# A change to a kernel

A Trainium2 kernel in Tile. Each change is traced through the code before it is run; then its result is given, and at the end why.

## The inputs

From the reference program:

~~~python
D_MODEL = 1024
BATCH = 1
SEQ = 256
DEPTH = 2
CTX_LEN = 256
GRID_W = 64
HEAD_DIM = 64
MIX_W = D_MODEL
A_HEADS = D_MODEL // (4 * HEAD_DIM)
A_DK = HEAD_DIM // 2
A_DV = HEAD_DIM
A_W = A_HEADS * HEAD_DIM
B_HEADS = 3 * D_MODEL // (8 * HEAD_DIM)
B_KV_HEADS = 2
B_W = B_HEADS * HEAD_DIM
B_KV_W = B_KV_HEADS * HEAD_DIM
C_HEADS = 3 * D_MODEL // (8 * HEAD_DIM)
C_W = C_HEADS * HEAD_DIM
WIN_H = 8
WIN_W = 16
Q_BLOCK = 128
ROPE_THETA = 10000.0
EPS = 1e-6
SPLIT_SIZES = (A_W, A_W, A_W, A_W, B_W, B_KV_W, B_KV_W, B_W, C_W, C_W, C_W, C_W)
IN_W = sum(SPLIT_SIZES)
N_MIXERS = 2
RMS_EPS = 1e-6
LN_EPS = 1e-5
GMLP_EXPAND = 2
GMLP_WIDTH = GMLP_EXPAND * D_MODEL
GMLP_CHUNK = 128
GMLP_GROUPS = 8
GMLP_GROUP_WIDTH = GMLP_WIDTH // GMLP_GROUPS
HEADS_PER_GROUP = D_MODEL // HEAD_DIM
DILATED_GROUPS = ((128, 1), (512, 4), (2048, 16))
N_DIL_GROUPS = len(DILATED_GROUPS)
ATTN_WIDTH = HEADS_PER_GROUP * HEAD_DIM
ATTN_BLOCK = 128
N_A_LAYERS = (DEPTH + 1) // 2
def setup_inputs(seed=0):
    out = dict(first_inputs(seed))
    for name, value in second_inputs(seed + 1).items():
        if name != "x":
            out[name + "_2"] = value
    return out
def setup_inputs(seed=0):
    import zlib
    import numpy as np
    out = dict(_drawn_inputs(seed))
    spreads = {}
    factors = {'norm_g': 4.282,
     'b_ada': 4.317,
     'diff_q_norm': 8.0,
     'diff_k_norm': 8.0,
     'lambda_q1': 5.256,
     'lambda_k1': 7.892,
     'lambda_q2': 8.0,
     'lambda_k2': 8.0,
     'diff_subln': 6.096,
     'gqa_q_norm': 8.0,
     'gqa_k_norm': 8.0,
     'nat_q_norm': 8.0,
     'nat_k_norm': 8.0,
     'nat_rpb': 8.0,
     'a_ln_b_2': 30.265,
     'norm_post_2': 4.885,
     'a_ln_g_2': 8.0,
     'a_b_s_2': 4.253}
    for name, (base, spread) in spreads.items():
        noise = np.random.default_rng([zlib.crc32(name.encode()), seed]).standard_normal(out[name].shape)
        drawn = base * np.exp(spread * noise) if base else spread * noise
        out[name] = jnp.asarray(drawn.astype(out[name].dtype))
    for name, factor in factors.items():
        out[name] = (out[name] * factor).astype(out[name].dtype)
    return out
~~~

## The kernel

This version passes the check below. Parts that the changes do not touch are left out, as marked.

~~~python
import math
from contextlib import ExitStack
import numpy as np
import concourse.bass as bass
import concourse.tile as tile
from concourse import mybir
from concourse.masks import make_identity
from concourse._compat import with_exitstack
F32 = mybir.dt.float32
F32R = mybir.dt.float32r
F16 = mybir.dt.float16
BF16 = mybir.dt.bfloat16
AF = mybir.ActivationFunctionType
ALU = mybir.AluOpType
AX = mybir.AxisListType
PSUM = bass.MemoryType.PSUM
P = 128
D = 1024
KC = D // P
EPS = 1e-6
LN_EPS = 1e-5
NEG = -1.0e30
BANKS = {"pj": 3, "sc": 2, "tr": 2}
NW, NRAW, NEARLY = 8, 3, 12
PSCALE = 2.0**14
PLAIN = ("", "", "", "")
HALF = ("", "g", "", "g")
MOST = ("g", "g", "", "g")
KINDS = ("A", "A", "B", "B", "C", "C", "C")
YCOL = (0, 128, 256, 448, 640, 768, 896)
class Line:
    def __init__(self):
        self.t = 0.0
        self.tasks = []
        self.free = {}
    def add(self, gen, delay=0.0, after=()):
        task = {"gen": gen, "at": self.t + delay, "delay": delay, "after": list(after), "done": None}
        self.tasks.append(task)
        return task
    def spend(self, us):
        self.t += us
    def at(self, task):
        if any(d["done"] is None for d in task["after"]):
            return None
        return max([task["at"]] + [d["done"] + task["delay"] for d in task["after"]])
    def step(self, task):
        try:
            d = next(task["gen"])
            task["after"] = []
            task["at"] = self.t + d
        except StopIteration:
            task["done"] = self.t
            self.tasks.remove(task)
    def poll(self):
        while True:
            for task in self.tasks:
                at = self.at(task)
                if at is not None and at <= self.t:
                    break
            else:
                return
            self.step(task)
    def finish(self, *tasks):
        while [x for x in (tasks or self.tasks) if x["done"] is None]:
            at, _, task = min(
                (self.at(x), i, x) for i, x in enumerate(self.tasks) if self.at(x) is not None
            )
            self.t = max(self.t, at)
            self.step(task)
    def take(self, what, n, of):
        held = self.free.setdefault(what, [0.0] * of)
        held.sort()
        if held[n - 1] > self.t:
            return False
        held[:n] = [math.inf] * n
        return True
    def give(self, what, n, later=0.0):
        held = self.free[what]
        for _ in range(n):
            held[held.index(math.inf)] = self.t + later
@with_exitstack
def tile_kernel(ctx, tc, a, out):
    nc = tc.nc
    per = ctx.enter_context(tc.tile_pool(name="per", bufs=1))
    wpool = ctx.enter_context(tc.tile_pool(name="wpool", bufs=1))
    sm = ctx.enter_context(tc.tile_pool(name="sm", bufs=1))
    hpool = ctx.enter_context(tc.tile_pool(name="hpool", bufs=1))
    scr = ctx.enter_context(tc.tile_pool(name="scr", bufs=1))
    psum = ctx.enter_context(tc.tile_pool(name="psum", bufs=1, space=PSUM))
    ident = per.tile([P, P], F32, name="ident")
    make_identity(nc, ident)
    mhalf = per.tile([P, 8], F32, name="mhalf")
    nc.gpsimd.memset(mhalf, -0.5)
    xs = per.tile([P, 2, D], F32, name="xs")
    ccol = per.tile([P, KC, 2], F32, name="ccol")
    gcols = per.tile([P, 2, KC], F32, name="gcols")
    nc.sync.dma_start(ccol, a["ccol"])
    nc.sync.dma_start(gcols, a["gcols"])
    line = Line()
    def urgent(n):
        def deco(f):
            def g(*p, **k):
                with tc.high_priority(n):
                    return f(*p, **k)
            return g
        return deco
    stage = [wpool, NRAW]
    def load_raw(src, q):
        pool, n = stage
        raw = pool.tile([P, 2, 512], F32, tag="raw", bufs=n, name="raw")
        w = src.shape[2]
        nk = 1024 // w
        flat = raw.rearrange("p k c -> p (k c)").rearrange("p (k c) -> p k c", c=w)
        nc.sync.dma_start(flat, src[:, nk * q : nk * q + nk, :])
        return raw
    def load_piece(src, q, how=""):
        w = src.shape[2]
        nk = 1024 // w
        flat = lambda t: t.rearrange("p k c -> p (k c)").rearrange("p (k c) -> p k c", c=w)
        raw = load_raw(src, q)
        hi = wpool.tile([P, 2, 512], F32R, tag="whi", bufs=NW, name="whi")
        lo = wpool.tile([P, 2, 512], F32R, tag="wlo", bufs=NW, name="wlo")
# ... lines 123 to 132 left out
    def load_w(src, how=PLAIN):
        return [c for q in range(src.shape[2] // P) for c in load_piece(src, q, how[q])]
    def mm3(ps, act, tb, w, c0, c1, k0=0, first=True, last=True, ks=range(KC)):
# ... lines 136 to 147 left out
    def rstd_of(ss, n, scale, eps, tag):
        ms = sm.tile([P, 8], F32, tag=tag + "m", bufs=4, name="ms")
        nc.gpsimd.tensor_scalar(ms[:, :n], ss, scale, eps, ALU.mult, ALU.add)
        rs = sm.tile([P, 8], F32, tag=tag + "r", bufs=4, name="rs")
        nc.gpsimd.tensor_tensor(rs[:, :n], ms[:, :n], mhalf[:, :n], ALU.pow)
        return rs[:, :n]
    def s512(name):
        return scr.tile([P, 512], F32, tag="s512", bufs=3, name=name)
    def bank(tag, name, shape=(P, 512)):
        return psum.tile(list(shape), F32, tag=tag, bufs=BANKS[tag], name=name)
    po_bank = psum.tile([P, 2, 2, P], F32, name="po_bank")
    po_next = [0]
    def po_slot():
        po_next[0] ^= 1
        return po_bank[:, po_next[0]]
    def x_act():
        return tuple(hpool.tile([P, KC, 256], F32R, tag=f"hx{t}", name=f"hx{t}") for t in "hl")
    def row_rstd(x, vec=False):
        ss = sm.tile([P, 2], F32, tag="hss", bufs=4, name="hss")
        for hf in range(2):
            junk = scr.tile([P, 512], BF16, tag="sq", bufs=1, name="junk")
            xh = x[:, hf * 512 : (hf + 1) * 512]
            if vec:
                nc.vector.tensor_tensor_reduce(junk, xh, xh, 1.0, 0.0, ALU.mult, ALU.add, ss[:, hf : hf + 1])
            else:
                nc.scalar.activation(junk, xh, AF.Square, accum_out=ss[:, hf : hf + 1])
        sst = sm.tile([P, 1], F32, tag="hst", bufs=4, name="hst")
        nc.vector.tensor_tensor(sst, ss[:, 0:1], ss[:, 1:2], ALU.add)
        return rstd_of(sst, 1, 1.0 / D, EPS, "h")
# ... lines 177 to 180 left out
        ps = bank("tr", "hps", (P, 4, P))
# ... lines 182 to 209 left out
    def row_halves(t, src):
        nc.sync.dma_start(t, src.partition_broadcast(P))
        return [t[:, hf * 512 : (hf + 1) * 512] for hf in range(2)]
    def y_to_act(c, tb, act, scale):
        hi, lo = act
        n = len(c)
        ps = bank("tr", "yps", (P, 4, P))
        for i, (src, _) in enumerate(c):
            nc.tensor.transpose(ps[:, i, :], src, ident)
        c0 = c[0][1]
        t = slice(tb * P, (tb + 1) * P)
        nc.scalar.mul(hi[:, c0 : c0 + n, t], ps[:, :n, :], scale)
        nc.vector.scalar_tensor_tensor(
            lo[:, c0 : c0 + n, t], ps[:, :n, :], scale, hi[:, c0 : c0 + n, t].bitcast(F32), ALU.mult, ALU.subtract
        )
    def split_v(dst, src, wk, eng=nc.vector):
        w = src.shape[-1]
        of = lambda t: t.rearrange("p (n m d) -> p n m d", m=dst.shape[2], d=64)
        v1, v2, v3 = (dst[:, :, :, i, :] for i in range(3))
        nc.scalar.copy(v1, of(src))
        r1 = of(wk.tile([P, 256], F32, tag="vr", bufs=1, name="vr")[:, :w])
        eng.tensor_tensor(r1, of(src), v1, ALU.subtract)
        nc.gpsimd.tensor_copy(v2, r1)
        nc.gpsimd.tensor_tensor(v3, r1, v2, ALU.subtract)
    @urgent(400)
    def softmax_t(pss, n, nm, sign, z, wk):
        nch = n // P
        pe = wk.tile([P, n], F32, tag="pe", bufs=2, name="pe")
        zs = [z] + [small(1, "zp", 4) for _ in pss[1:]]
        c = 0
        for ps, zz in zip(pss, zs):
            w = ps.shape[-1]
            nc.scalar.activation(pe[:, c : c + w], ps, AF.Exp, bias=nm, scale=sign, accum_out=zz)
            c += w
        for zz in zs[1:]:
            nc.gpsimd.tensor_tensor(z, z, zz, ALU.add)
        pp = wk.tile([P, 2, n], F16, tag="pp", bufs=2, name="pp")
        nc.scalar.mul(pp[:, 0, :], pe, PSCALE)
        nc.vector.scalar_tensor_tensor(pp[:, 1, :], pe, PSCALE, pp[:, 0, :], ALU.mult, ALU.subtract)
        pt = wk.tile([P, 2, nch, P], F16, tag="pt", bufs=3, name="pt")
        nc.sync.dma_start_transpose(
            out=pt.rearrange("p a c q -> p (a c) q"), in_=pp.rearrange("p a n -> p (a n)")
        )
        return pt
    @urgent(40)
    def scores(units):
        for i in range(3):
            for o, q, k in units:
                nc.tensor.matmul(o, q[i == 2], k[i == 1], start=(i == 0), stop=(i == 2))
    @urgent(80)
    def pv(ps, pt, vs):
        n = len(vs)
        for i, v in enumerate(vs):
            v = v.rearrange("p t d -> p (t d)")
            nc.tensor.matmul(ps, pt[:, 0, i, :], v[:, 0:128], start=(i == 0), stop=False)
            nc.tensor.matmul(ps[:, 64:128], pt[:, 0, i, :], v[:, 128:192], start=False, stop=False)
            nc.tensor.matmul(ps, pt[:, 1, i, :], v[:, 0:128], start=False, stop=(i == n - 1))
    def small(w, tag, bufs=4):
        return sm.tile([P, w], F32, tag=tag, bufs=bufs, name=tag)
    def first_block():
        with ExitStack() as st:
            pool = lambda name, **k: st.enter_context(tc.tile_pool(name=name, **k))
# ... lines 272 to 274 left out
            x1d = dr.tile([2, P, D], F32, name="x1d")
            def act_tiles(strm):
                if strm == "x":
                    return x_act()
                return tuple(hp.tile([P, KC, 256], F32R, tag=f"h{strm}{t}", name=f"h{strm}{t}") for t in "hl")
            H = {"x": act_tiles("x"), "c": act_tiles("c")}
            yc = [hp.tile([P, D], F32, name=f"yc{tb}") for tb in range(2)]
            ytok = [xs[:, 0, :], xs[:, 1, :], yc[0], yc[1]]
            consts = {}
            bcol = tb_.tile([P, 2, 3, KC], F32, name="bcol")
            nc.sync.dma_start(bcol, a["bcol"])
            nc.gpsimd.tensor_scalar(bcol[:, :, 1, :], bcol[:, :, 1, :], 1.0, None, ALU.add)
            th = tb_.tile([P, KC, 2], F32, name="cth")
            nc.scalar.activation(th, ccol, AF.Tanh, scale=0.5)
            csil = tb_.tile([P, KC, 2], F32, name="csil")
            nc.vector.scalar_tensor_tensor(csil, th, 1.0, ccol, ALU.add, ALU.mult)
            nc.vector.tensor_scalar(csil, csil, 0.5, None, ALU.mult)
            cst = tb_.tile([P, KC, 32], F32, name="cst")
            nc.vector.memset(cst, 0.0)
            nc.vector.tensor_copy(cst[:, :, 0:2], csil)
            sel = tb_.tile([P, 2], F32, name="sel")
            nc.vector.tensor_reduce(
                sel, ident.rearrange("p (a b) -> p b a", a=4)[:, 0:2, :], AX.X, ALU.add
            )
            mcol = [tb_.tile([P, 3, 2, KC], F32, name=f"mcol{l}") for l in range(2)]
            def ada(l, s):
                ps = bank("sc" if l == 0 and s < 4 else "pj", "adaps")
                for q in range(4):
                    raw = load_raw(a["w_ada"][l, s], q)
                    for k in (2 * q, 2 * q + 1):
                        r = slice(32 * (k % 4), 32 * (k % 4) + 32)
                        nc.tensor.matmul(
                            ps[r, :], cst[:, k, :], raw[:, k % 2, :], start=(k < 4), stop=(k >= 4)
                        )
                rows = s512("rows")
                nc.scalar.copy(rows, ps)
                cps = bank("tr", "cps", (P, 4, 2))
                for j in range(4):
                    nc.tensor.matmul(cps[:, j, :], rows[:, j * P : (j + 1) * P], sel, start=True, stop=True)
                k = slice(4 * (s % 2), 4 * (s % 2) + 4)
                o = mcol[l][:, s // 2, :, k].rearrange("p i k -> p k i")
                nc.vector.tensor_tensor(
                    o, cps, bcol[:, l, s // 2, k].unsqueeze(2).to_broadcast([P, 4, 2]), ALU.add
                )
                if s // 2 == 1:
# ... lines 320 to 322 left out
            def h_halves(l, blks, rstds, hfs):
                for hf in hfs:
                    for blk in blks:
                        act, i = (H["x"], 0) if blk < 2 else (H["c"], 1)
                        make_h_half(
                            ytok[blk], rstds[blk], hf, slice((blk % 2) * P, (blk % 2) * P + P), act,
                            mcol[l][:, 1, i, :], mcol[l][:, 0, i, :],
                        )
# ... lines 331 to 345 left out
            def slab_state(l, s, kd):
                vw = 64 if kd == "B" else 128
                qk = [wk.tile([P, 4, 2, P], F32R, tag="qk" + t, bufs=2, name="qk") for t in "hl"]
                qx = None
                if kd == "B":
                    qx2 = wk.tile([P, 2, 4, P], F32R, tag="aux", bufs=1, name="qx")
                    qx = [qx2[:, i] for i in range(2)]
                vt = wk.tile([P, 4, vw // 64, 3, 64], BF16, tag="vt", bufs=2, name="vt")
                bias = None
                if kd == "C":
                    bias = wk.tile([P, 2, 2, 256], F32, tag="aux", bufs=1, name="rpb")
                    for hh in range(2):
                        for tb in range(2):
                            nc.sync.dma_start(bias[:, hh, tb, :], a["rpb"][l, 2 * (s - 4) + hh, tb])
                return qk, qx, vt, bias, {}
            def project(l, s, kd, S, blk, w, tabs, gtab, subt):
                qw = 192 if kd == "B" else 128
                vw = 64 if kd == "B" else 128
                gw = 192 if kd == "B" else 128
                d = 32 if kd == "A" else 64
                qk, qx, vt, bias, gates = S
                strm, tb = ("x", blk) if blk < 2 else ("c", blk - 2)
                full = strm == "x" or l == 0
                act = H[strm]
                ps = bank("pj", "pj")
                c0 = 0 if full else qw
                c1 = 512 if full else 256 + vw
                mm3(ps[:, : c1 - c0], act, tb, w, c0, c1)
                pj = wk.tile([P, 512], F32, tag="ev", bufs=4, name="ev")
# ... lines 375 to 377 left out
                sq = scr.tile([P, 256], F32, tag="sq", bufs=1, name="sq")
                nc.scalar.activation(sq[:, c0:256], ps[:, : 256 - c0], AF.Square)
                ss = small(8, "ss")
                nc.vector.tensor_reduce(
                    ss[:, :ng], sq[:, c0:256].rearrange("p (g d) -> p g d", d=d), AX.X, ALU.add
                )
                rs = rstd_of(ss[:, :ng], ng, 1.0 / d, EPS, "q")
                if full:
                    tg = wk.tile([P, 192], F32, tag="tg", bufs=1, name="tg")
                    nc.scalar.activation(tg[:, :gw], pj[:, cg : cg + gw], AF.Tanh, scale=0.5)
                    gt_ = wk.tile([P, 192], F32, tag=f"gate{blk}", bufs=2 if blk < 2 else 1, name="gate")
                    nc.vector.scalar_tensor_tensor(
                        gt_[:, :gw], tg[:, :gw], 1.0, pj[:, cg : cg + gw], ALU.add, ALU.mult
                    )
                    if kd == "A":
# ... lines 393 to 398 left out
                fin = wk.tile([P, 320], F32, tag="fin", bufs=2, name="fin")
                if strm == "x" and kd != "C":
                    t1 = wk.tile([P, 256], F32, tag="t1", bufs=1, name="t1")
                    t2 = wk.tile([P, 256], F32, tag="t2", bufs=1, name="t2")
# ... lines 403 to 407 left out
                    for i in range(2):
                        nc.vector.tensor_tensor(hv(fin, i), hv(t1, i), hv(t2, 1 - i), ALU.add)
                else:
                    times_tab(nc.vector, kd, fin, qn, gtab[kd], full)
                if kd == "B":
                    nc.gpsimd.tensor_copy(fin[:, 256:320], fin[:, 192:256])
                wins = (0, 192, 128) if kd == "B" else (0, 128)
                tp = bank("tr", "tp", (P, 4, P))
                b0 = 0 if full else 1
                for i, c in enumerate(wins):
                    if i == 1 or full:
                        nc.tensor.transpose(tp[:, i, :], fin[:, c : c + P], ident)
                parts = [(tp[:, b0:2, :], [t[:, blk, b0:2, :] for t in qk])]
                if kd == "B" and full:
                    parts.append((tp[:, 2, :], [t[:, blk, :] for t in qx]))
                for src, (hi, lo) in parts:
                    nc.scalar.copy(hi, src)
                    nc.vector.tensor_tensor(lo, src, hi.bitcast(F32), ALU.subtract)
            def attend(l, s, kd, S, blk, lam):
                d = 32 if kd == "A" else 64
                qk, qx, vt, bias, gates = S
                strm, tb = ("x", blk) if blk < 2 else ("c", blk - 2)
                kb0 = 0 if strm == "x" else 2
                nk = (4 - kb0) * P
                yt = ytok[blk]
                gate = gates[blk]
                if kd == "A":
                    prs = [[(64 * hh + 32 * m, qk, hh) for m in range(2)] for hh in range(2)]
                elif kd == "B":
                    prs = [[(0, qk, 0), (64, qk, 0)], [(0, qx, 0)]]
                else:
                    prs = [[(0, qk, 0), (64, qk, 1)]]
                for ip, pr in enumerate(prs):
                    n = len(pr)
                    us, scs = [], []
                    for r0, qt, vh in pr:
                        sc_ = bank("sc", "sc")
                        r = slice(r0, r0 + d)
                        us.append((
                            sc_[:, :nk],
                            [t[r, blk, 0, :] if qt is qk else t[r, blk, :] for t in qt],
                            [t[r, kb0:4, 1, :] for t in qk],
                        ))
                        scs.append(sc_)
                    scores(us)
                    po = po_slot()
                    z = small(2, "z", 6)
                    for i, (r0, qt, vh) in enumerate(pr):
                        ps = scs[i][:, :nk]
                        nm = small(1, "nm")
                        if kd == "C" and strm == "x":
                            m1, m2 = small(1, "m1"), small(1, "m2")
                            nc.vector.tensor_reduce(m1, ps[:, 256:], AX.X, ALU.max)
                            nc.vector.tensor_tensor_reduce(
                                ps[:, :256], ps[:, :256], bias[:, i, tb, :], 1.0, m1, ALU.add, ALU.max, m2
                            )
                            nc.vector.tensor_scalar(nm, m2, -1.0, None, ALU.mult)
                        else:
                            nc.vector.tensor_reduce(nm, ps, AX.X, ALU.max, negate=True)
                        pt = softmax_t([ps], nk, nm, 1.0, z[:, i : i + 1], wk)
                        pv(po[:, i, :], pt, [vt[:, kb, vh] for kb in range(kb0, 4)])
                    rz = small(2, "rz", 6)
                    nc.vector.reciprocal(rz[:, :n], z[:, :n])
                    ov = wk.tile([P, 2, 64], F32, tag="ov", bufs=2, name="ov")
                    nc.vector.tensor_reduce(
                        ov[:, :n, :], po[:, :n, :].rearrange("p m (t d) -> p m d t", t=2), AX.X, ALU.add
                    )
                    if kd == "A":
                        lr = small(1, "lr")
                        nc.gpsimd.tensor_tensor(lr, rz[:, 1:2], lam, ALU.mult)
                        nc.vector.tensor_scalar(ov[:, 1, :], ov[:, 1, :], lr, None, ALU.mult)
                        od = wk.tile([P, 64], F32, tag="od", bufs=2, name="od")
# ... lines 480 to 482 left out
                        oq = wk.tile([P, 64], F32, tag="oq", bufs=1, name="oq")
                        so = small(1, "so")
                        nc.scalar.activation(oq, od, AF.Square, scale=1.0 / PSCALE, accum_out=so)
                        ro = rstd_of(so, 1, 1.0 / 64, EPS, "o")
                        c = slice(64 * ip, 64 * ip + 64)
                        nc.vector.scalar_tensor_tensor(
                            yt[:, YCOL[s] + 64 * ip : YCOL[s] + 64 * ip + 64], od, ro, gate[:, c],
# ... lines 490 to 498 left out
            def h_all(l, blk):
                rs = {blk: row_rstd(ytok[blk])}
                h_halves(l, (blk,), rs, (0, 1))
            def y_out(ya, blk, cs_):
                yt = ytok[blk]
                y_to_act(
                    [(yt[:, c * P : (c + 1) * P], c) for c in cs_], blk % 2,
                    ya["x" if blk < 2 else "c"], 0.5 / PSCALE,
                )
            gd = [dr.tile([2, KC, P], F32, name=f"gd{l}") for l in range(2)]
            def gates_out(l):
                ps = bank("tr", "gps")
                nc.tensor.transpose(ps[0:16, 0:P], mcol[l][:, 2, :, :].rearrange("p i k -> p (i k)"), ident)
                g = s512("grow")[0:16, 0:P]
                nc.scalar.copy(g, ps[0:16, 0:P])
                nc.sync.dma_start(gd[l].rearrange("i k p -> (i k) p"), g)
            def gates_of(l, i):
                return row_halves(
                    scr.tile([P, D], F32, tag="rowb", bufs=1, name="gtb"), gd[l][i].rearrange("k p -> (k p)")
                )
            def residual(l, blk):
                if l == 0:
                    load_x((blk,))
                else:
                    nc.sync.dma_start(ytok[blk], x1d[blk])
            def out_proj(l, blk, ya, ws, gt):
                strm, tb = ("x", blk) if blk < 2 else ("c", blk - 2)
                for n in range(2):
                    c = slice(n * 512, (n + 1) * 512)
                    ps = bank("pj", "ops")
                    mm3(ps, ya[strm], tb, ws[n], 0, 512)
                    o = ytok[blk][:, c]
                    nc.vector.tensor_tensor(ps, ps, gt[n], ALU.mult)
                    nc.vector.tensor_tensor(o, o, ps, ALU.add)
                    if l == 0 and strm == "x":
                        nc.sync.dma_start(x1d[tb, :, c], o)
            def load_x(blks):
                for blk in blks:
                    src = a["x" if blk < 2 else "ctx"]
                    nc.sync.dma_start(ytok[blk], src[(blk % 2) * P : (blk % 2) * P + P, :])
            with tc.tile_pool(name="stage", bufs=1) as early:
# ... lines 540 to 555 left out
            for nm, w in (("cosA", 32), ("sinA", 32), ("cosB", 64), ("sinB", 64)):
                t = tb_.tile([P, 2, w], F32, name=nm)
                nc.sync.dma_start(t, a[nm])
                consts[nm] = t
            for l in range(2):
                gains = tb_.tile([P, 448], F32, tag="gains", name="gains")
# ... lines 562 to 565 left out
                lp = tb_.tile([P, 2, 32], F32, tag="lp", name="lp")
                nc.vector.tensor_tensor(lp, lamv[:, 0:2, :], lamv[:, 2:4, :], ALU.mult)
                ld = tb_.tile([P, 2], F32, tag="ld", name="ld")
                nc.vector.tensor_reduce(ld, lp, AX.X, ALU.add)
                le = tb_.tile([P, 2], F32, tag="le", name="le")
                nc.scalar.activation(le, ld, AF.Exp)
                lam = tb_.tile([P, 1], F32, tag="lam", name="lam")
                nc.vector.tensor_tensor(lam, le[:, 0:1], le[:, 1:2], ALU.subtract)
                nc.vector.tensor_scalar(lam, lam, float(np.float32(lam_init)), None, ALU.add)
                for c0, c1, f in ((0, 32, 32.0**-0.5), (64, 128, 0.125), (192, 256, 0.125), (320, 448, 1.0 - lam_init)):
                    nc.vector.tensor_scalar(gains[:, c0:c1], gains[:, c0:c1], f, None, ALU.mult)
# ... lines 577 to 582 left out
                for kd, n, dd in (("A", 2, 32), ("B", 2, 64)):
                    for cn in ("cos", "sin"):
                        t = tb_.tile([P, 2, n, dd], F32, tag=cn + kd + "t", name=cn + kd + "t")
# ... lines 586 to 594 left out
                for s in range(7):
                    kd = KINDS[s]
                    w = w0 if l == 0 and s == 0 else load_w(a["w_in"][l, s], PLAIN if l else MOST)
                    S = slab_state(l, s, kd)
# ... lines 599 to 663 left out
    def post_add(tb, parts, npost, dst=None):
        ssp = small(4, "pss", 2)
        ts = []
        for i, (ps, c) in enumerate(parts):
            w = ps.shape[-1]
            junk = scr.tile([P, 512], BF16, tag="sq", bufs=1, name="junk")
            nc.scalar.activation(junk[:, :w], ps, AF.Square, accum_out=ssp[:, i : i + 1])
            ts.append(s512("otmp")[:, :w])
            nc.vector.tensor_tensor(ts[i], ps, npost[:, c], ALU.mult)
            if i:
                nc.vector.tensor_tensor(ssp[:, 0:1], ssp[:, 0:1], ssp[:, i : i + 1], ALU.add)
        rs = rstd_of(ssp[:, 0:1], 1, 1.0 / D, EPS, "p")
        for t, (_, c) in zip(ts, parts):
            nc.vector.scalar_tensor_tensor(xs[:, tb, c], t, rs, xs[:, tb, c], ALU.mult, ALU.add)
            if dst is not None:
                nc.sync.dma_start(dst[tb * P : (tb + 1) * P, c], xs[:, tb, c])
    def row(t, src):
        nc.sync.dma_start(t, src.partition_broadcast(P))
        return t
    def gmlp(hx):
        with ExitStack() as st:
            pool = lambda name, **k: st.enter_context(tc.tile_pool(name=name, **k))
            wk = pool("gwk", bufs=1)
            gp = pool("gp", bufs=1)
            lng = gp.tile([P, 2048], F32, name="lng")
            nc.sync.dma_start(lng, a["ln_g"][0].partition_broadcast(P))
            lnb = gp.tile([P, 2048], F32, name="lnb")
            nc.sync.dma_start(lnb, a["ln_b"][0].partition_broadcast(P))
            bs = gp.tile([P, 8], F32, name="bs")
            nc.sync.dma_start(bs, a["b_s"])
            ws = gp.tile([P, 8, P], F32, name="ws")
# ... lines 695 to 700 left out
            vn = [gp.tile([P, 2048], F32, name=f"vn{tb}") for tb in range(2)]
            st6 = [gp.tile([P, 4, 6], F32, name=f"st6_{tb}") for tb in range(2)]
            vws = {}
            for s, tb in ((0, 0), (1, 0), (0, 1), (1, 1), (2, 0), (2, 1), (3, 0), (3, 1)):
                    if tb == 0:
                        vws[s] = load_w(a["a_w_in"][s], HALF if s < 2 else PLAIN)
                    w = vws[s]
                    pj = bank("pj", "pj")
                    mm3(pj, hx, tb, w, 0, 512)
                    c = slice(s * 512, (s + 1) * 512)
                    nc.scalar.activation(vn[tb][:, c], pj, AF.Gelu)
                    nc.vector.bn_stats(st6[tb][:, s, :], vn[tb][:, c])
            for tb in range(2):
                mv = sm.tile([P, 2], F32, tag="mv", bufs=2, name="mv")
                nc.vector.bn_aggr(mv, st6[tb])
                rs = rstd_of(mv[:, 1:2], 1, 1.0, LN_EPS, "l")
                for s in range(4):
                    c = slice(s * 512, (s + 1) * 512)
                    nc.vector.tensor_scalar(vn[tb][:, c], vn[tb][:, c], mv[:, 0:1], rs, ALU.subtract, ALU.mult)
                    nc.vector.tensor_tensor(vn[tb][:, c], vn[tb][:, c], lng[:, c], ALU.mult)
                    nc.vector.tensor_tensor(vn[tb][:, c], vn[tb][:, c], lnb[:, c], ALU.add)
            ya = tuple(gp.tile([P, 16, 256], F32R, name=t) for t in ("yh", "yl"))
            for g in range(8):
                w = load_w(a["a_w_in"][4 + g])
                for tb in range(2):
                    pj = bank("pj", "pj")
                    mm3(pj, hx, tb, w, 0, 512)
                    sv = bank("sc", "sv", (P, 256))
                    nc.tensor.matmul(
                        sv, ws[:, g, :], vn[tb][:, g * 256 : (g + 1) * 256], start=True, stop=True
                    )
                    gu = wk.tile([P, 256], F32, tag="gu", bufs=2, name="gu")
                    nc.scalar.activation(gu, pj[:, 0:256], AF.Gelu)
                    tz = wk.tile([P, 256], F32, tag="tz", bufs=2, name="tz")
                    nc.scalar.activation(tz, pj[:, 256:512], AF.Tanh, scale=0.5)
                    nc.vector.scalar_tensor_tensor(gu, sv, bs[:, g : g + 1], gu, ALU.add, ALU.mult)
                    nc.vector.scalar_tensor_tensor(tz, tz, 1.0, pj[:, 256:512], ALU.add, ALU.mult)
                    y = wk.tile([P, 256], F32, tag="gy", bufs=2, name="gy")
                    nc.vector.tensor_tensor(y, gu, tz, ALU.mult)
                    y_to_act([(y[:, i * P : (i + 1) * P], 2 * g + i) for i in range(2)], tb, ya, 0.5)
            npost = row(gp.tile([P, D], F32, name="npost"), a["npost"][0])
            pss = [[bank("sc", "ops")] for tb in range(2)]
            wo = lambda n, kh: load_w(a["a_w_out"][2 * n + kh])
            for kh in range(2):
# ... lines 745 to 748 left out
            for tb in range(2):
                pss[tb].append(bank("pj", "ops"))
                for kh in range(2):
                    mm3(pss[tb][1], ya, tb, w1[kh], 0, 512, k0=8 * kh, first=(kh == 0), last=(kh == 1))
                post_add(tb, [(pss[tb][n], slice(512 * n, 512 * n + 512)) for n in range(2)], npost)
                if tb == 0:
                    h2 = x_act()
                    npre = row_halves(gp.tile([P, D], F32, name="npre"), a["npre"][1])
                make_h_gain(tb, h2, npre)
            return h2
    def dilated(hx):
        with ExitStack() as st:
            pool = lambda name, **k: st.enter_context(tc.tile_pool(name=name, **k))
            wk = pool("dwk", bufs=1)
            dp = pool("dp", bufs=1)
            mask = dp.tile([P, 1152], F32, name="mask")
            nc.sync.dma_start(mask, a["dmask"])
            rope = {}
            for nm in ("cosD", "sinD"):
                rope[nm] = dp.tile([P, 2, 64], F32, name=nm)
                nc.sync.dma_start(rope[nm], a[nm])
            ya = tuple(dp.tile([P, KC, 256], F32R, name=t) for t in ("yh", "yl"))
            def proj(w, tb, n=512):
                pj = bank("pj", "pj")[:, :n]
                mm3(pj, hx, tb, w, 0, n)
                return pj
            def rotate(pj, w, tb):
                t2 = wk.tile([P, 512], F32, tag="t2", bufs=1, name="t2")[:, :w]
                fin = wk.tile([P, 512], F32, tag="fin", bufs=2, name="fin")[:, :w]
                v3 = lambda t: t.rearrange("p (g d) -> p g d", d=64)
                hv = lambda t, j: t.rearrange("p (g two h) -> p g two h", two=2, h=32)[:, :, j, :]
                tab = lambda nm: rope[nm][:, tb, :].unsqueeze(1).to_broadcast([P, w // 64, 64])
                for j in range(2):
                    st_ = rope["sinD"][:, tb, 32 * (1 - j) : 32 * (2 - j)].unsqueeze(1).to_broadcast([P, w // 64, 32])
                    nc.vector.tensor_tensor(hv(t2, j), hv(pj[:, :w], 1 - j), st_, ALU.mult)
                nc.vector.tensor_tensor(v3(fin), v3(pj[:, :w]), tab("cosD"), ALU.mult)
                nc.vector.tensor_tensor(fin, fin, t2, ALU.add)
                return fin
            def rotate_pe(fin, n, tb, qk, g0):
                tp = bank("tr", "tp", (P, 4, P))
                for i in range(n):
                    nc.tensor.transpose(tp[:, i, :], fin[:, i * P : (i + 1) * P], ident)
                line.spend(0.11 * n)
                hi, lo = (t[:, 2 * g0 : 2 * g0 + n, tb * P : (tb + 1) * P] for t in qk)
                nc.scalar.copy(hi, tp[:, :n, :])
                nc.vector.tensor_tensor(lo, tp[:, :n, :], hi.bitcast(F32), ALU.subtract)
                yield 1.6
            def attend(pr, tb, qk, v01, v2, gate):
                nkb = tb + 1
                nk = nkb * P
                madd = mask[:, 0:384] if tb == 0 else mask[:, 384:1152]
                cuts = [(0, 3)] if tb == 0 else [(0, 2), (2, 3)]
                z = small(2, "z", 6)
                yq = wk.tile([P, P], F32, tag="yq", bufs=2, name="yq")
                tiles = {}
                def head_scores(hh):
                    r = slice(64 * hh, 64 * hh + 64)
                    us = []
                    for g0, g1 in cuts:
                        sc_ = bank("sc", "sc")
                        tiles[hh, g0] = sc_[:, : (g1 - g0) * nk]
                        for g in range(g0, g1):
                            us.append((
                                sc_[:, (g - g0) * nk : (g - g0 + 1) * nk],
                                [t[r, 2 * g, tb * P : (tb + 1) * P] for t in qk],
                                [t[r, 2 * g + 1, 0:nk] for t in qk],
                            ))
                    return us
                pts = {}
                def soft(hh):
                    nm = 3.0e38
                    for g0, g1 in cuts:
                        ps, m = tiles[hh, g0], small(1, "nm")
                        nc.vector.tensor_tensor_reduce(
                            ps, ps, madd[:, g0 * nk : g1 * nk], -0.125, nm, ALU.add, ALU.min, m
                        )
                        nm = m
                    pts[hh] = softmax_t([tiles[hh, g0] for g0, _ in cuts], 3 * nk, nm, -1.0, z[:, hh : hh + 1], wk)
                if tb == 0:
                    while not line.take("sc", 2, 2):
                        yield 0.3
                    for u in zip(*[head_scores(hh) for hh in range(2)]):
                        scores(u)
                    line.spend(1.3)
                    for hh in range(2):
                        soft(hh)
                    line.give("sc", 2, 3.5)
                    yield 6.0
                else:
                    for hh in range(2):
                        while not line.take("sc", 2, 2):
                            yield 0.3
                        for u in head_scores(hh):
                            scores([u])
                        line.spend(1.4)
                        soft(hh)
                        line.give("sc", 2, 3.5)
                        if hh == 0:
                            yield 3.0
                    yield 3.0
                while not line.take("po", 1, 1):
                    yield 0.3
                po = po_slot()
                vs = lambda hh: [
                    (v01[:, g, kb, hh] if g < 2 else v2[:, kb, hh]) for g in range(3) for kb in range(nkb)
                ]
                pv(po[:, 0, :], pts[0], vs(0))
                line.spend(0.45 * nkb)
                yield 1.5 if tb == 0 else 3.0
                pv(po[:, 1, :], pts[1], vs(1))
                line.spend(0.45 * nkb)
                line.give("po", 1, 1.2)
                rz = small(2, "rz", 6)
                nc.vector.reciprocal(rz, z)
                ov = wk.tile([P, 2, 64], F32, tag="ov", bufs=2, name="ov")
                nc.vector.tensor_reduce(ov, po.rearrange("p m (t d) -> p m d t", t=2), AX.X, ALU.add)
                for hh in range(2):
                    c = slice(64 * hh, 64 * hh + 64)
                    nc.vector.scalar_tensor_tensor(
                        yq[:, c], ov[:, hh, :], rz[:, hh : hh + 1], gate[:, c], ALU.mult, ALU.mult
                    )
                yield 3.0
                y_to_act([(yq, pr)], tb, ya, 0.5 / PSCALE)
                line.spend(0.11)
                yield 1.5
            ys = [None, None]
            def pair(pr, last):
                qk = [wk.tile([P, 6, 256], F32R, tag="qk" + t, bufs=2, name="qk") for t in "hl"]
                v01 = wk.tile([P, 2, 2, 2, 3, 64], BF16, tag="v01", bufs=2, name="v01")
                v2 = wk.tile([P, 2, 2, 3, 64], BF16, tag="v2", bufs=2, name="v2")
                turned, gates = {}, {}
                def qkv(i, tb):
                    pj = proj(ws[i], tb)
                    fin = rotate(pj, 512 if i == 0 else 256, tb)
                    if i == 1:
                        split_v(v01[:, :, tb], pj[:, 256:512], wk)
                    turned[i, tb] = line.add(rotate_pe(fin, 4 - 2 * i, tb, qk, 2 * i), 3.5)
                def vz(tb):
                    pj = proj(ws[2], tb, 256)
                    split_v(v2[:, tb : tb + 1], pj[:, :P], wk)
                    tg = wk.tile([P, P], F32, tag="tg", bufs=1, name="tg")
                    nc.scalar.activation(tg, pj[:, P:], AF.Tanh, scale=0.5)
                    gates[tb] = wk.tile([P, P], F32, tag=f"gate{tb}", bufs=2, name="gate")
                    nc.vector.scalar_tensor_tensor(gates[tb], tg, 1.0, pj[:, P:], ALU.add, ALU.mult)
                    after = [turned[i, b] for i in range(2) for b in range(tb + 1)] + [y for y in ys if y]
                    ys[tb] = line.add(attend(pr, tb, qk, v01, v2, gates[tb]), 0.0, [x for x in after if x["done"] is None])
                ws = {}
                for i in range(2):
# ... lines 897 to 904 left out
            npost = row(dp.tile([P, D], F32, name="npost"), a["npost"][1])
            ws = [load_w(a["b_w_out"][n]) for n in range(2)]
            part = {}
            for tb, n in ((0, 0), (0, 1), (1, 0)):
                part[tb, n] = bank("pj", "ops")
                mm3(part[tb, n], ya, tb, ws[n], 0, 512, ks=range(7))
            line.finish(ys[0])
            for n in range(2):
                mm3(part[0, n], ya, 0, ws[n], 0, 512, ks=(7,))
            post_add(0, [(part[0, n], slice(512 * n, 512 * n + 512)) for n in range(2)], npost, out)
            line.finish()
            mm3(part[1, 0], ya, 1, ws[0], 0, 512, ks=(7,))
            parts = [(part[1, 0], slice(0, 512))]
            for c0 in (512, 768):
                ps = bank("sc", "ops")[:, :256]
                mm3(ps, ya, 1, ws[1], c0 - 512, c0 - 256)
                parts.append((ps, slice(c0, c0 + 256)))
            post_add(1, parts, npost, out)
    hx = gmlp(first_block())
    with tc.manual_schedule(engines={mybir.EngineType.PE}):
        dilated(hx)
def _slabs(w, c=512):
    k, n = w.shape
    return np.ascontiguousarray(w.reshape(k // P, P, n // c, c).transpose(2, 1, 0, 3))
def _first_columns():
    r = lambda o, n: list(range(o, o + n))
    cols = []
    for i in range(2):
        for o in (0, 256, 512, 768):
            cols += r(o + 128 * i, 128)
    for i in range(2):
        cols += r(1024 + 192 * i, 192) + r(1408 + 64 * i, 64) + r(1536 + 64 * i, 64) + r(1664 + 192 * i, 192)
    for i in range(3):
        for o in (2048, 2432, 2816, 3200):
            cols += r(o + 128 * i, 128)
    return np.array(cols)
def _axial(d):
    nf = d // 4
    inv = np.float32(10000.0) ** (-np.arange(nf, dtype=np.float32) / np.float32(nf))
    t = np.arange(256)
    row = (t // 64).astype(np.float32)
    col = (t % 64).astype(np.float32)
    ang = np.concatenate([row[:, None] * inv, col[:, None] * inv], axis=-1).astype(np.float32)
    return np.cos(ang), np.sin(ang)
def _tables(cos, sin, scale=1.0):
    f = lambda m: np.ascontiguousarray(m.reshape(2, P, -1).transpose(1, 0, 2).astype(np.float32))
    return f(np.concatenate([cos, cos], -1)), f(np.concatenate([sin, -sin], -1))
def _layout(inp):
    g = lambda n: np.asarray(inp[n])
    f32 = np.float32
    A = {}
# ... lines 956 to 966 left out
    for l in range(2):
        dq, dk, bq, bk = (g(n)[l] for n in ("diff_q_norm", "diff_k_norm", "gqa_q_norm", "gqa_k_norm"))
        nq, nk, sl = (g(n)[l] for n in ("nat_q_norm", "nat_k_norm", "diff_subln"))
        gains.append(
            np.concatenate([dq, dk, bq, bk, nq, nk, np.tile(sl, 2)])
        )
    A["gains"] = np.stack(gains)
    A["lams"] = np.stack(
        [np.stack([g(n)[l] for n in ("lambda_q1", "lambda_q2", "lambda_k1", "lambda_k2")]) for l in range(2)]
    )
    t = np.arange(256)
    r, c = t // 64, t % 64
    dr = r[None, :] - r[:, None] + 7
    dc = np.clip(c[None, :] - c[:, None] + 15, 0, 30)
    c0 = np.clip(c - 8, 0, 48)
    win = (c[None, :] >= c0[:, None]) & (c[None, :] < c0[:, None] + 16)
    rpb = g("nat_rpb")[:, :, dr, dc]
    A["rpb"] = np.ascontiguousarray(np.where(win, rpb, f32(NEG)).reshape(2, 6, 2, P, 256).astype(f32))
    A["cosA"], A["sinA"] = _tables(*_axial(32))
    A["cosB"], A["sinB"] = _tables(*_axial(64))
    cols = list(range(2048, 4096))
    for i in range(8):
        cols += list(range(256 * i, 256 * i + 256)) + list(range(4096 + 256 * i, 4096 + 256 * i + 256))
    A["a_w_in"] = _slabs(g("a_w_in_2")[0][:, np.array(cols)])
    wo = g("a_w_out_2")[0]
    A["a_w_out"] = np.stack([_slabs(wo[1024 * kh : 1024 * kh + 1024, 512 * n : 512 * n + 512])[0]
                             for n in range(2) for kh in range(2)])
    A["ln_g"] = np.ascontiguousarray(g("a_ln_g_2"))
    A["ln_b"] = np.ascontiguousarray(g("a_ln_b_2"))
    A["w_s"] = np.ascontiguousarray(g("a_w_s_2")[0].transpose(2, 0, 1))
    A["b_s"] = np.ascontiguousarray(g("a_b_s_2")[0].T)
    A["npost"] = np.ascontiguousarray(g("norm_post_2"))
    qk, vz = [], []
    for p in range(8):
        blk = lambda i, j: list(range(3072 * i + 1024 * j + 128 * p, 3072 * i + 1024 * j + 128 * p + 128))
        qk += blk(0, 0) + blk(0, 1) + blk(1, 0) + blk(1, 1) + blk(2, 0) + blk(2, 1) + blk(0, 2) + blk(1, 2)
        vz += blk(2, 2) + blk(3, 0)
    w = g("b_w_in_2")[0]
    A["b_w_qk"] = _slabs(w[:, np.array(qk)]).reshape(8, 2, P, KC, 512)
    A["b_w_vz"] = _slabs(w[:, np.array(vz)], 256)
    A["b_w_out"] = _slabs(g("b_w_out_2")[0])
    inv = f32(1.0) / (f32(10000.0) ** (np.arange(0, 64, 2, dtype=f32) / f32(64)))
    ang = np.arange(256, dtype=f32)[:, None] * inv[None, :]
    A["cosD"], A["sinD"] = _tables(np.cos(ang), np.sin(ang))
    rel = t[:, None] - t[None, :]
    ms = []
    for win_, dil in ((128, 1), (512, 4), (2048, 16)):
        ok = (rel >= 0) & (rel <= win_) & (rel % dil == 0)
        ms.append(np.where(ok, f32(0), f32(NEG)))
    m0 = np.concatenate([m[:P, :P] for m in ms], 1)
    m1 = np.concatenate([m[P:, :] for m in ms], 1)
    A["dmask"] = np.ascontiguousarray(np.concatenate([m0, m1], 1).astype(f32))
    return A
def kernel(**inputs):
    import concourse.bacc as bacc
    from concourse.bass_utils import run_bass_kernel_spmd
    nc = bacc.Bacc("TRN2", target_bir_lowering=False, num_devices=1)
    A = _layout(inputs)
    arrays, aps = {}, {}
    for name, arr in A.items():
        arr = np.ascontiguousarray(arr)
        arrays[f"in_{name}"] = arr
        aps[name] = nc.dram_tensor(f"in_{name}", arr.shape, mybir.dt.from_np(arr.dtype), kind="ExternalInput").ap()
    out = nc.dram_tensor("out_x", (256, D), F32, kind="ExternalOutput").ap()
    with tile.TileContext(nc, schedule_with_timeline_sim=True) as tc:
        tile_kernel(tc, aps, out)
    r = run_bass_kernel_spmd(nc, [arrays], core_ids=[0])
    return r.results[0]["out_x"].reshape(1, 256, D)
~~~

## The check

Each version is built for the chip and then run in the instruction-level simulator with its race detector on. The run must end, and the outputs must be finite and agree with the reference within bounds. A version can fail by a data race, a semaphore race, a deadlock, NaN or inf, wrong values, a read of memory that it has not written, or a refusal by the build. The simulator fills memory that was never written with NaN and refuses most reads of bytes that still belong to an earlier tile. Tile gives a tile its slot at its first write; tiles of one tag take their slots in the order in which the code first writes them, while other ready work may be reordered; a deadlock over slots is found when the kernel is built. The race detector takes semaphore waits and drains, with what follows from them, as order. Queue order serves between TensorE's matmuls and transposes, except in the row-tile case below; on another engine it does not order a compute instruction's write after an earlier compute instruction's read, whatever the distance. It also counts as data races, when nothing orders them, two engines on one PSUM bank and 32-partition quadrant, reads included; two matmuls from different row tiles of one tiling mode into one bank and quadrant; and two Pool instructions in which different Q7 cores both read or both write the same 16 partitions, the cores being counted from each operand's start partition. A wait on an engine's compute instruction covers its earlier compute instructions. Most reads of SBUF or PSUM bytes last written under another tensor's name are refused, padding included.

## Change 1, to the kernel above

~~~diff
--- before.py
+++ after.py
@@ -797,39 +797,48 @@
                 nkb = tb + 1
                 nk = nkb * P
                 madd = mask[:, 0:384] if tb == 0 else mask[:, 384:1152]
-                cuts = [(0, 3)] if tb == 0 else [(0, 2), (2, 3)]
+                cuts = (((0, 2), (1,)), ((0,), (2, 1)))
+                order = (0, 2, 1)
                 z = small(2, "z", 6)
                 yq = wk.tile([P, P], F32, tag="yq", bufs=2, name="yq")
                 tiles = {}
-                def head_scores(hh):
-                    r = slice(64 * hh, 64 * hh + 64)
-                    us = []
-                    for g0, g1 in cuts:
-                        sc_ = bank("sc", "sc")
-                        tiles[hh, g0] = sc_[:, : (g1 - g0) * nk]
-                        for g in range(g0, g1):
-                            us.append((
-                                sc_[:, (g - g0) * nk : (g - g0 + 1) * nk],
-                                [t[r, 2 * g, tb * P : (tb + 1) * P] for t in qk],
-                                [t[r, 2 * g + 1, 0:nk] for t in qk],
-                            ))
+                def head_scores(hh, banks, at):
+                    us = {}
+                    for ic, gs in enumerate(cuts[hh]):
+                        sc_ = banks[ic][:, at[ic] : at[ic] + len(gs) * nk]
+                        tiles[hh, ic] = sc_
+                        for j, g in enumerate(gs):
+                            c, r0 = (4, 64 * hh) if g == 2 else (2 * hh, 64 * g)
+                            us[g] = (
+                                sc_[:, j * nk : (j + 1) * nk],
+                                [t[r0 : r0 + 64, c, tb * P : (tb + 1) * P] for t in qk],
+                                [t[r0 : r0 + 64, c + 1, 0:nk] for t in qk],
+                            )
                     return us
                 pts = {}
                 def soft(hh):
                     nm = 3.0e38
-                    for g0, g1 in cuts:
-                        ps, m = tiles[hh, g0], small(1, "nm")
+                    c = 0
+                    for ic, gs in enumerate(cuts[hh]):
+                        ps, m = tiles[hh, ic], small(1, "nm")
+                        w = len(gs) * nk
                         nc.vector.tensor_tensor_reduce(
-                            ps, ps, madd[:, g0 * nk : g1 * nk], -0.125, nm, ALU.add, ALU.min, m
+                            ps, ps, madd[:, c : c + w], -0.125, nm, ALU.add, ALU.min, m
                         )
                         nm = m
-                    pts[hh] = softmax_t([tiles[hh, g0] for g0, _ in cuts], 3 * nk, nm, -1.0, z[:, hh : hh + 1], wk)
+                        c += w
+                    pts[hh] = softmax_t(
+                        [tiles[hh, ic] for ic in range(2)], 3 * nk, nm, -1.0, z[:, hh : hh + 1], wk
+                    )
                 if tb == 0:
                     while not line.take("sc", 2, 2):
                         yield 0.3
-                    for u in zip(*[head_scores(hh) for hh in range(2)]):
-                        scores(u)
-                    line.spend(1.3)
+                    banks = [bank("sc", "sc") for _ in range(2)]
+                    us = [head_scores(hh, banks, (256 * hh, P * hh)) for hh in range(2)]
+                    for hh in range(2):
+                        scores([us[hh][0], us[hh][1]])
+                    scores([us[0][2], us[1][2]])
+                    line.spend(1.0)
                     for hh in range(2):
                         soft(hh)
                     line.give("sc", 2, 3.5)
@@ -838,9 +847,10 @@
                     for hh in range(2):
                         while not line.take("sc", 2, 2):
                             yield 0.3
-                        for u in head_scores(hh):
-                            scores([u])
-                        line.spend(1.4)
+                        us = head_scores(hh, [bank("sc", "sc") for _ in range(2)], (0, 0))
+                        scores([us[0], us[1]])
+                        scores([us[2]])
+                        line.spend(1.0)
                         soft(hh)
                         line.give("sc", 2, 3.5)
                         if hh == 0:
@@ -850,7 +860,7 @@
                     yield 0.3
                 po = po_slot()
                 vs = lambda hh: [
-                    (v01[:, g, kb, hh] if g < 2 else v2[:, kb, hh]) for g in range(3) for kb in range(nkb)
+                    (v01[:, g, kb, hh] if g < 2 else v2[:, kb, hh]) for g in order for kb in range(nkb)
                 ]
                 pv(po[:, 0, :], pts[0], vs(0))
                 line.spend(0.45 * nkb)
@@ -999,7 +1009,9 @@
     qk, vz = [], []
     for p in range(8):
         blk = lambda i, j: list(range(3072 * i + 1024 * j + 128 * p, 3072 * i + 1024 * j + 128 * p + 128))
-        qk += blk(0, 0) + blk(0, 1) + blk(1, 0) + blk(1, 1) + blk(2, 0) + blk(2, 1) + blk(0, 2) + blk(1, 2)
+        for hh in (slice(0, 64), slice(64, 128)):
+            qk += blk(0, 0)[hh] + blk(1, 0)[hh] + blk(0, 1)[hh] + blk(1, 1)[hh]
+        qk += blk(2, 0) + blk(2, 1) + blk(0, 2) + blk(1, 2)
         vz += blk(2, 2) + blk(3, 0)
     w = g("b_w_in_2")[0]
     A["b_w_qk"] = _slabs(w[:, np.array(qk)]).reshape(8, 2, P, KC, 512)
@@ -1013,8 +1025,8 @@
     for win_, dil in ((128, 1), (512, 4), (2048, 16)):
         ok = (rel >= 0) & (rel <= win_) & (rel % dil == 0)
         ms.append(np.where(ok, f32(0), f32(NEG)))
-    m0 = np.concatenate([m[:P, :P] for m in ms], 1)
-    m1 = np.concatenate([m[P:, :] for m in ms], 1)
+    m0 = np.concatenate([ms[g][:P, :P] for g in (0, 2, 1)], 1)
+    m1 = np.concatenate([ms[g][P:, :] for g in (0, 2, 1)], 1)
     A["dmask"] = np.ascontiguousarray(np.concatenate([m0, m1], 1).astype(f32))
     return A
 def kernel(**inputs):
~~~

### Trace

1. The hunks, in order.
- `cuts`, `order`: banks now hold tuples of groups per head; `order = (0, 2, 1)`.
- `head_scores`: takes `banks` and `at`; new `qk` index `c` and partition start `r0`; `tiles` keyed by bank number `ic`.
- `soft`: walks `madd` with a running column `c`; passes two PSUM slices to `softmax_t`.
- `tb == 0`: two "sc" banks shared by both heads; three `scores` calls.
- `tb == 1`: two "sc" banks per head; `scores([us[0], us[1]])`, then `scores([us[2]])`.
- `vs`: groups in `order`.
- `_layout`: columns of `b_w_qk` slab 0 reordered; `dmask` in group order 0, 2, 1.

2. Layout of `qk`. Slab 0 per pair is now, in 64-column pieces: for head 0, q0, q1, k0, k1; for head 1, q0, q1, k0, k1 (`blk(i, j)`: i group, j = q, k, v). That is 512 columns. `rotate` works on groups `d=64`, each still one head's q or k, so the rope is unchanged. `rotate_pe(fin, 4, tb, qk, 0)` transposes 128-column chunks into `qk` indices 0..3:
- index 0: head 0 q, group 0 on partitions 0-63, group 1 on 64-127;
- index 1: head 0 k; index 2: head 1 q; index 3: head 1 k.
For slab 1, `qkv` passes `2 * i` = 2 as `g0`, so `2 * g0` = 4 and indices 4, 5 get q2, k2, head 0 on 0-63 and head 1 on 64-127. The v columns `blk(0, 2) + blk(1, 2)` keep their place. The code picks `c, r0 = (2 * hh, 64 * g)` for g < 2 and `(4, 64 * hh)` for g = 2, with k at `c + 1`. Both agree with the table above, and both matmul operands start at `r0`, so the row tile is legal.

3. Placement for `tb == 0`, `nk` = 128. Call the banks A and B. Head 0 has `at` = (0, 0), head 1 has (256, 128).
- head 0, A[0:256]: g0 at 0:128 (row 0), g2 at 128:256 (`r0` = 0).
- head 0, B[0:128]: g1 (row 64).
- head 1, A[256:384]: g0 (row 0).
- head 1, B[128:384]: g2 at 128:256 (`r0` = 64), g1 at 256:384 (row 64).
The ranges are disjoint and end at 384 of 512. Do two row tiles write one bank? A receives row 0 only, B row 64 only. The row-tile race does not arise here.

4. Written-bits for `tb == 0`. The Trainium skill, "PSUM — Partial Sum Buffer", states that a first matmul clears the bits of the whole bank on the quadrants it writes, not the data, so two groups that both start and are open together in one bank and quadrant break. `scores` interleaves its units: `start=(i == 0)` for every unit, then two accumulating rounds. Does one call hold two units in one bank? Call 1: A[0:128] and B[0:128]. Call 2: A[256:384] and B[256:384]. Call 3: A[128:256] and B[128:256]. One unit per bank each time. A later start clears bits of groups whose three matmuls are already issued, and matmuls complete in program order, so finished sums survive.

5. Placement for `tb == 1`, `nk` = 256, `at` = (0, 0).
- head 0: A[0:512] holds g0 at 0:256 and g2 at 256:512, both row 0; B[0:256] holds g1, row 64.
- head 1: A[0:256] holds g0, row 0; B[0:512] holds g2 at 0:256 and g1 at 256:512, both row 64.
A slice of 512 fp32 fills one bank exactly. `scores([us[0], us[1]])` again has one unit in each bank, and `scores([us[2]])` opens its group after the neighbour's closed. Across allocations a slot can change row tile, but the new tile's first write waits for the release of the old one, whose last accessors are the Vector reduce and the Scalar Exp; those waited on the old matmuls.

6. Mask and value order. Flattened, `cuts[0]` is 0, 2, 1 and `cuts[1]` is 0, 2, 1. `m0` is 128 × 384 and `m1` is 128 × 768 in that order, total 1152 as `mask` declares. In `soft`, `tb == 0`: head 0 reads `madd[0:256]`, then `[256:384]`; head 1 reads `[0:128]`, then `[128:384]`. For `tb == 1`: head 0 reads 0:512 and 512:768; head 1 reads 0:256 and 256:768. `softmax_t` concatenates the slices into `pe` in the same order, widths summing to `3 * nk`. `vs` lists `g in order`, then `kb`, so chunk i of `pt` meets its own values: for `tb == 1`, chunks 2, 3 are g2 with `v2[:, kb, hh]`, chunks 4, 5 are g1 with `v01[:, 1, kb, hh]`. Every column read from PSUM was written by one of the units in steps 3 and 5.

7. The chained minimum. `nm = 3.0e38` seeds the first reduce and the second takes the first's `m` as seed. For `tb == 0` this now uses four "nm" tiles per `attend`, with `bufs=4`. Each is read only by the next reduce or by that head's Exp, which waits on no later "nm" tile, so the ring cannot close on itself. `tb == 0` now has one "zp" per head: the second Exp writes it through `accum_out=zz` before the GpSimd add reads it from SBUF.

8. New sharing for `tb == 0`: both heads in one bank. `soft(0)` has Vector rewriting A[0:256] and B[0:128], then Scalar reading them. `soft(1)` has Vector rewriting A[256:384] and B[128:384], on all 128 partitions. Can head 1's Vector reduce overlap head 0's Exp in bank A? The addresses are disjoint, so no data dependency orders them, and the same skill page counts different columns of one bank and quadrant as a collision. The line `banks = [bank("sc", "sc") for _ in range(2)]` makes each bank a single tile, and both heads' slices are views of it. Tile serializes same-bank accesses of two engines within one tensor. In traced order on A: six-plus-three matmuls, reduce head 0, Exp head 0, reduce head 1, Exp head 1, each cross-engine pair with a wait. The same tracking keeps the reduce on B[0:128] behind call 3's matmuls into B[128:256]. The two reduces are on one engine and touch disjoint columns.

9. Slots and deadlock. Each branch takes two "sc" tiles against `BANKS["sc"]` = 2, between `line.take("sc", 2, 2)` and `soft` with no `yield`, so all readers are traced before the next allocation. First writes go A then B, in code order. TensorE runs under `manual_schedule`; the changed `line.spend` values (1.3 and 1.4 to 1.0) shift only the interleaving of tasks, and each matmul still depends only on work traced earlier. The tail of `pair` is left out and is not judged. The added waits of step 8 point backwards in trace order and form no cycle. Tile sizes are unchanged.

10. Weighing. Layout, masks and value order agree; each bank sees one row tile; no two accumulation groups are open in one bank. The riskiest new access is head 1's Vector reduce beside head 0's Exp in a shared bank for `tb == 0`, closed by `banks = [bank("sc", "sc") for _ in range(2)]`, which puts both under one tensor's bank tracking. The version is expected to pass; a bank race there is the remaining risk.

Verdict before the run: it passes the check (chance of passing: 82 in 100).

### Result

The version passed the check. It also gave the right result on a Trainium2 chip.

## Why change 1 passed

A near version failed with a data race:

~~~text
PsumBankConflict: PSUM bank conflict (core 0): PE WRITE(sc_10323) and the earlier PE WRITE(sc_10323) both use PSUM bank 1, partitions 0-31, and nothing orders them: the earlier instruction is PE instruction #5746 and engine PE is only synchronized with PE instructions through #5688. PSUM collision: two Tensor Engine matmuls from different row tiles (stationary operands at SBUF partitions 0 and 64, tiling mode 64x128) write the same PSUM bank quadrant (partitions 0-127 and 0-127) without ordering. The PE array runs different row tiles of one tiling mode concurrently; on trn2 this is NRT error 1004 (PSUM_COLLISION) at 4 or more fp32 columns per matmul and silently wrong sums at 1-2 columns.
[cut]
~~~

From that version to this one (the hunks that bear on the fault; 2 others are left out):

~~~diff
--- before.py
+++ after.py
@@ -798,14 +798,14 @@
                 nk = nkb * P
                 madd = mask[:, 0:384] if tb == 0 else mask[:, 384:1152]
-                cuts = [(0, 1, 2)] if tb == 0 else [(0, 2), (1,)]
-                order = [g for gs in cuts for g in gs]
+                cuts = (((0, 2), (1,)), ((0,), (2, 1)))
+                order = (0, 2, 1)
                 z = small(2, "z", 6)
                 yq = wk.tile([P, P], F32, tag="yq", bufs=2, name="yq")
                 tiles = {}
-                def head_scores(hh):
+                def head_scores(hh, banks, at):
                     us = {}
-                    for ic, gs in enumerate(cuts):
-                        sc_ = bank("sc", "sc")
-                        tiles[hh, ic] = sc_[:, : len(gs) * nk]
+                    for ic, gs in enumerate(cuts[hh]):
+                        sc_ = banks[ic][:, at[ic] : at[ic] + len(gs) * nk]
+                        tiles[hh, ic] = sc_
                         for j, g in enumerate(gs):
                             c, r0 = (4, 64 * hh) if g == 2 else (2 * hh, 64 * g)
@@ -829,13 +829,15 @@
                         c += w
                     pts[hh] = softmax_t(
-                        [tiles[hh, ic] for ic in range(len(cuts))], 3 * nk, nm, -1.0, z[:, hh : hh + 1], wk
+                        [tiles[hh, ic] for ic in range(2)], 3 * nk, nm, -1.0, z[:, hh : hh + 1], wk
                     )
                 if tb == 0:
                     while not line.take("sc", 2, 2):
                         yield 0.3
-                    us = [head_scores(hh) for hh in range(2)]
-                    for g0, g1 in ((0, 1), (1, 0), (2, 2)):
-                        scores([us[0][g0], us[1][g1]])
-                    line.spend(1.3)
+                    banks = [bank("sc", "sc") for _ in range(2)]
+                    us = [head_scores(hh, banks, (256 * hh, P * hh)) for hh in range(2)]
+                    for hh in range(2):
+                        scores([us[hh][0], us[hh][1]])
+                    scores([us[0][2], us[1][2]])
+                    line.spend(1.0)
                     for hh in range(2):
                         soft(hh)
@@ -846,5 +848,5 @@
                         while not line.take("sc", 2, 2):
                             yield 0.3
-                        us = head_scores(hh)
+                        us = head_scores(hh, [bank("sc", "sc") for _ in range(2)], (0, 0))
                         scores([us[0], us[1]])
                         scores([us[2]])
~~~

The easiest place to break was the bank that each score matmul writes. After the reordering, `c, r0 = (4, 64 * hh) if g == 2 else (2 * hh, 64 * g)` puts group 0 on partitions 0-63, group 1 on 64-127 and group 2 on the head's own half. The deciding rule, given alike by the message and by the Trainium skill, "PSUM — Partial Sum Buffer": matmuls from different row tiles of one tiling mode run concurrently and may not write one bank and quadrant unordered.

`cuts = (((0, 2), (1,)), ((0,), (2, 1)))` keeps it: the first bank receives only `r0` = 0, the second only `r0` = 64, for both heads and both `tb`.

The near version had `cuts = [(0, 1, 2)] if tb == 0 else [(0, 2), (1,)]` for both heads. For `tb == 0` each head's single bank took group 0 (row 0) and group 1 (row 64). For `tb == 1`, head 1 put group 0 (row 0) beside group 2 (row 64). The message names two writes to `sc_10323` from stationary operands at partitions 0 and 64; likely the `tb == 0` bank, traced earlier, though the pair is not named. In the kernel before the change, `r = slice(64 * hh, 64 * hh + 64)` gave each bank one row tile.

The trace in hindsight. The forecast was right. Steps 3 and 5 decided it: "A receives row 0 only, B row 64 only" is the property that the near version lacked. Step 10 ranked the Vector reduce beside the Exp in a shared bank as the riskiest access; the race detector raised nothing there and the chip result was right, while the near version's failure fell on the row tiles. Step 8 rested on Tile's bank tracking, which no printed line shows. Step 9 left the omitted tail of `pair` unjudged; the run ended, so no deadlock arose.

To carry over. When a change moves matmul operands between partition starts such as 0 and 64, list for each PSUM bank the start partition of every matmul that writes it, per head and per branch, and check that unordered writers of one bank share a row tile.
